# A change to a kernel

A Trainium2 kernel in raw Bass. Each change is traced through the code before it is run; then its result is given, and at the end why.

## The inputs

From the reference program:

~~~python
D_MODEL = 1024
BATCH = 1
SEQ = 512
DEPTH = 2
N_MIXERS = 4
HEAD_DIM = 64
GROUP_WIDTH = D_MODEL // N_MIXERS
GROUP_HEADS = GROUP_WIDTH // HEAD_DIM
DIFF_DIM = HEAD_DIM // 2
ROPE_THETA = 10000.0
Q_BLOCK = 128
GDN_CHUNK = 64
CONV_K = 4
D_FF = ((8 * D_MODEL // 3 + 255) // 256) * 256
RWKV_DECAY_LORA = 64
RWKV_A_LORA = 64
RWKV_V_LORA = 32
RWKV_G_LORA = 160
N_MOD = 9
EPS = 1e-6
LNX_EPS = 64e-5
SPLIT_SIZES = (
    3 * GROUP_WIDTH,
    3 * GROUP_WIDTH,
    3 * GROUP_WIDTH,
    GROUP_HEADS, GROUP_HEADS, GROUP_WIDTH,
    GROUP_WIDTH, GROUP_WIDTH, GROUP_WIDTH,
    RWKV_DECAY_LORA, RWKV_A_LORA, RWKV_G_LORA,
)
RWKV_START = 9 * GROUP_WIDTH + 2 * GROUP_HEADS + GROUP_WIDTH
kernel_name = "hybrid_parallel_heads_diff_stick_gdn_rwkv7_macaron_adaln"
~~~

The reference program's inputs, by name, type and shape:

~~~text
x: float32 [1, 512, 1024]
c: float32 [1, 1024]
ada_w: float32 [2, 1024, 9216]
ada_b: float32 [2, 9216]
norm_g: float32 [2, 3, 1024]
ffn_w13: float32 [2, 2, 1024, 5632]
ffn_w2: float32 [2, 2, 2816, 1024]
w_in: float32 [2, 1024, 3624]
w_out: float32 [2, 1024, 1024]
diff_qk_g: float32 [2, 2, 32]
diff_lambda: float32 [2, 4, 32]
diff_subln_g: float32 [2, 64]
gdn_conv_w: float32 [2, 4, 768]
gdn_a_log: float32 [2, 4]
gdn_dt_bias: float32 [2, 4]
gdn_norm_g: float32 [2, 64]
rwkv_mu: float32 [2, 1056]
rwkv_w0: float32 [2, 256]
rwkv_w_up: float32 [2, 64, 256]
rwkv_a0: float32 [2, 256]
rwkv_a_up: float32 [2, 64, 256]
rwkv_g_up: float32 [2, 160, 256]
rwkv_k_k: float32 [2, 256]
rwkv_k_a: float32 [2, 256]
rwkv_r_k: float32 [2, 4, 64]
rwkv_lnx_w: float32 [2, 256]
rwkv_lnx_b: float32 [2, 256]
rwkv_vmix_down: float32 [1, 1024, 32]
rwkv_vmix_mu: float32 [1, 32]
rwkv_v0: float32 [1, 256]
rwkv_vmix_up: float32 [1, 32, 256]
~~~

## The kernel

This version passes the check below. Parts that the changes do not touch are left out, as marked.

~~~python
from contextlib import ExitStack
import math
import numpy as np
import concourse.bass as bass
from concourse import mybir
F32 = mybir.dt.float32
ALU = mybir.AluOpType
ACT = mybir.ActivationFunctionType
AX = mybir.AxisListType
D, S, L = 1024, 512, 2
P = 128
KT = D // P
F = ((8 * D // 3 + 255) // 256) * 256
FT = F // P
# ... lines 15 to 20 left out
FH = FT // 2
ADA = 9 * D // 256
ADA_FIRST = 2 * D // 256
# ... lines 24 to 37 left out
for _name, _n in [("ident", 128), ("ones", 128), ("group32", 128), ("group64", 128), ("rot", 128),
# ... lines 39 to 41 left out
                  ("sel_beta", 256), ("sel_head", 512), ("reset", 512), ("eps", 1), ("lnx_eps", 1), ("one", 1)]:
# ... lines 43 to 62 left out
def constants():
# ... lines 64 to 69 left out
    put("ones", np.ones((P, P)))
# ... lines 71 to 85 left out
    put("neg_ones", -np.ones((P, P)))
# ... lines 87 to 99 left out
    put("eps", np.full((P, 1), EPS))
    put("lnx_eps", np.full((P, 1), LNX_EPS))
    put("one", np.ones((P, 1)))
# ... lines 103 to 107 left out
def trunk(nc, x_t, cond, params, lora, consts, rope_t, w_ada_start, w_ada_next, w_ada, w_13, w_2, w_proj, w_out, out_t):
    with ExitStack() as ctx:
# ... lines 110 to 122 left out
        h = sb("h", P, KT, S)
        xn = sb("xn", P, KT, S)
        x_lo = sb("x_lo", P, KT, S, dt=F32R, over=address["xn"])
        area = sb("area", P, 54, S)
        area_r = sb("area_r", P, 54, S, dt=F32R, over=address["area"])
        x_hi = area_r[:, X_HI:X_HI + KT, :]
        cst = sb("cst", P, NCONST)
        par = sb("par", P, NPARAM)
        rs = sb("rs", P, S)
        acc = sb("acc", P, 2, 256)
        condc = sb("condc", P, KT)
        mod = sb("mod", P, 72)
# ... lines 135 to 147 left out
        def sem(name):
            for a, b in (("ffn1_", "ffn_"), ("ffn2_", "ffn_"), ("mix_", "proj_"), ("dq_", "r_")):
                name = name.replace(a, b)
            if name not in signals:
                signals[name] = ctx.enter_context(nc.semaphore(name))
            return signals[name]
        def const(name, n=128, at=0, rows=P):
            a = CONSTS[name] + at
            return cst[0:rows, a:a + n]
# ... lines 157 to 159 left out
        def unit(u, a=0, b=S, r0=0, r1=P):
            return area[r0:r1, u, a:b]
        def units(u, n, k, w):
            return area[:, u:u + n, :].rearrange("p u s -> p (u s)").rearrange("p (k w) -> p k w", w=w)
        def bank(b, a=0, e=512, r0=0, r1=P):
            return ps[r0:r1, b, a:e]
# ... lines 166 to 178 left out
        class Weights:
# ... lines 180 to 194 left out
                eng.wait_ge(loaded[n % RING], 16 * (n // RING + 1))
                return ring[:, n % RING, 0:stream[n][1]]
            def high(self, act, stage, i, used, count):
                w = self.arrived(act, stage, "w", i)
                if i >= 2:
                    act.wait_ge(sem(used), count)
                act.activation(w_hi[:, i % 2, 0:w.shape[1]], w, ACT.Copy).then_inc(sem(f"{stage}_hi"), 1)
            def low(self, dve, stage, i):
                n = self.place(stage, "w", i)
                cols = stream[n][1]
                dve.wait_ge(sem(f"{stage}_hi"), i + 1)
                dve.tensor_tensor(w_lo[:, i % 2, 0:cols], ring[:, n % RING, 0:cols],
                                  w_hi[:, i % 2, 0:cols].bitcast(F32), ALU.subtract).then_inc(sem(f"{stage}_lo"), 1)
            def take(self, pe, stage, i):
                pe.wait_ge(sem(f"{stage}_lo"), i + 1)
                return w_hi[:, i % 2, :], w_lo[:, i % 2, :]
        def ada_signals(stage):
            return [f"{stage}_part", f"{stage}_acc", f"{stage}_ada"]
        def ada_sum(dve, stage, i, w=None):
            if w is None:
                w = weights.arrived(dve, stage, "a", i)
            if i >= 2:
                dve.wait_ge(sem(f"{stage}_ada"), i - 1)
            for k in range(KT):
                if k:
                    dve.wait_ge(sem(f"{stage}_part"), (KT - 1) * i + k)
                    ins = dve.scalar_tensor_tensor(out=acc[:, i % 2, :], in0=w[:, k * 256:k * 256 + 256],
                                                   scalar=condc[:, k:k + 1], in1=acc[:, i % 2, :],
                                                   op0=ALU.mult, op1=ALU.add)
                else:
                    ins = dve.tensor_scalar(acc[:, i % 2, :], w[:, 0:256], condc[:, 0:1], None, ALU.mult)
                ins.then_inc(sem(f"{stage}_part" if k < KT - 1 else f"{stage}_acc"), 1)
        def ada_columns(pe, stage, i, b, j):
            pe.wait_ge(sem(f"{stage}_acc"), i + 1)
            for e in range(2):
# ... lines 230 to 235 stand in the diff
            for k, ((wh, wl), (xh, xl)) in enumerate(terms):
                if ready:
                    pe.wait_ge(sem(ready), k // tiles + 1)
                for a, b in ((wh, xh), (wh, xl), (wl, xh)):
                    mm = pe.matmul(out, a, b, start=(i == 0), stop=(i == n - 1))
                    i += 1
            return mm
        order = []
        weights = Weights()
        previous = []
        def zero_previous(block, names):
            old = list(previous)
            previous.clear()
            previous.extend(names)
            for n in names:
                sem(n)
            @block.gpsimd
            def _(pool):
# ... lines 254 to 286 stand in the diff
        def modulation_dve(dve):
            link = in_order(dve, sem("mod_dve"))
            dve.wait_ge(sem("par_in"), 16)
            dl = prm("dlam", 0, 128).rearrange("p (a b d) -> p a b d", a=2, b=2)
            link(dve.tensor_tensor(lamt[:, 0:64].rearrange("p (a d) -> p a d", a=2),
                                   dl[:, :, 0, :], dl[:, :, 1, :], ALU.mult))
            link(dve.tensor_reduce(lamt[:, 64:66], lamt[:, 0:64].rearrange("p (a d) -> p a d", a=2),
                                   AX.X, ALU.add))
            link(dve.tensor_tensor(mod[:, 0:16], bank(4, 0, 16), prm("ada_b", 0, 16), ALU.add))
            norm_factor(dve, 0)
            dve.tensor_tensor(subg[:, :], prm("subln"), prm("one_minus"), ALU.mult)
            dve.wait_ge(sem("mod_exp"), 1)
            link(dve.tensor_tensor(lam[:, 2:3], lam[:, 0:1], lam[:, 1:2], ALU.subtract))
            link(dve.tensor_tensor(lam[:, 3:4], lam[:, 2:3], prm("lam_init"), ALU.add))
        def norm_factor(dve, n):
# ... lines 302 to 338 stand in the diff
                if k:
                    j = k - 1
                    dve.wait_ge(sem(f"{stage}_xhi"), j + 1)
                    dve.scalar_tensor_tensor(out=x_lo[:, j, :], in0=xn[:, j, :], scalar=mod[:, n * 24 + j:n * 24 + j + 1],
                                             in1=x_hi[:, j, :].bitcast(F32), op0=ALU.add, op1=ALU.subtract)\
                        .then_inc(sem(f"{stage}_xlo"), 1)
        def x_parts(k):
            return x_hi[:, k, :], x_lo[:, k, :]
        def ffn(n, stage, ada):
            n_ada = ADA - ADA_FIRST if ada else ADA_FIRST
            n_w = FT + 2 * KT
            def freed(i):
                return (f"{stage}_gate_up", i + 1) if i < FT else (f"{stage}_down", i - FT + 1)
            def part(w, f):
# ... lines 353 to 359 stand in the diff
                        sp.dma_start(par[:, :], params_l).then_inc(sem("par_in"), 16)
# ... lines 361 to 367 stand in the diff
                        while done < min(upto, n_ada):
                            if ada:
                                ada_columns(pe, stage, done, 4 if done < 4 else 5, 2 * (ADA_FIRST + done))
                            else:
                                ada_columns(pe, stage, done, 4, 2 * done)
                            done += 1
                    for f in range(FT):
                        w = weights.take(pe, stage, f)
                        if f >= 2:
                            pe.wait_ge(sem(f"{stage}_mul"), f - 1)
                        for up in range(2):
                            mm = product(pe, bank(2 * (f % 2) + up),
                                         [(part(w, 2 * k + up), x_parts(k)) for k in range(KT)],
                                         f"{stage}_xlo" if f + up == 0 else None)
                        mm.then_inc(sem(f"{stage}_gate_up"), 1)
                        columns(f)
                    pe.wait_ge(sem(f"{stage}_act_lo"), FT)
                    for i in range(2 * KT):
                        d, second = divmod(i, 2)
                        w = weights.take(pe, stage, FT + i)
                        if d >= 2 and not second:
                            pe.wait_ge(sem(f"{stage}_h"), d - 1)
                        for f in range(FH):
                            g = second * FH + f
                            for c, (a, b) in enumerate(((0, 1), (0, 0), (1, 1))):
                                mm = pe.matmul(bank(6 + d % 2), w[a][:, f * 128:f * 128 + 128], area_r[:, b * FT + g, :],
# ... lines 394 to 399 stand in the diff
                    for f in range(FT):
                        act.wait_ge(sem(f"{stage}_gate_up"), f + 1)
                        act.activation(unit(f), bank(2 * (f % 2)), ACT.Silu).then_inc(sem(f"{stage}_silu"), 1)
# ... lines 403 to 410 stand in the diff
                    def ada_next():
                        nonlocal done
                        if done < n_ada:
                            ada_sum(dve, stage, done)
                            done += 1
                    norm_dve(dve, n, stage)
                    for f in range(FT):
                        dve.wait_ge(sem(f"{stage}_silu"), f + 1)
                        dve.tensor_tensor(unit(f), bank(2 * (f % 2) + 1), unit(f), ALU.mult).then_inc(sem(f"{stage}_mul"), 1)
                        weights.low(dve, stage, f + 2)
                        dve.wait_ge(sem(f"{stage}_act_hi"), f + 1)
                        dve.tensor_tensor(area_r[:, f, :], unit(f), area_r[:, FT + f, :].bitcast(F32), ALU.subtract)\
                            .then_inc(sem(f"{stage}_act_lo"), 1)
                        ada_next()
                    if ada:
                        dve.wait_ge(sem(f"{stage}_ada"), 4)
                        dve.tensor_tensor(mod[:, 16:24], bank(4, 16, 24), prm("ada_b", 16, 8), ALU.add)\
                            .then_inc(sem(f"{stage}_mod"), 1)
                        dve.wait_ge(sem(f"{stage}_mod"), 1)
                        dve.tensor_scalar(half[:, 0:8], mod[:, 16:24], 0.5, None, ALU.mult).then_inc(sem(f"{stage}_mod"), 1)
                        dve.wait_ge(sem(f"{stage}_mod"), 2)
                    for i in range(FT + 2, n_w + 2):
                        if i < n_w:
                            weights.low(dve, stage, i)
                        ada_next()
                        d, second = divmod(i - FT - 2, 2)
                        if second:
                            residual_dve(dve, n, d, (f"{stage}_down", 2 * d + 2), f"{stage}_h")
                    if ada:
                        dve.wait_ge(sem(f"{stage}_ada"), n_ada)
                        dve.tensor_tensor(mod[:, 24:72], bank(5, 24, 72), prm("ada_b", 24, 48), ALU.add)\
                            .then_inc(sem(f"{stage}_mod"), 1)
                        dve.wait_ge(sem(f"{stage}_mod"), 3)
                        norm_factor(dve, 1)
                        norm_factor(dve, 2)
                        dve.tensor_copy(half[:, 8:16], mod[:, 40:48])
                        dve.tensor_scalar(half[:, 16:24], mod[:, 64:72], 0.5, None, ALU.mult)
# ... lines 448 to 452 left out
            for i in tiles_:
                last = dve.tensor_scalar(unit(CONV + i), unit(GDN_IN + i), prm("conv", 18 + i), None, ALU.mult)
            link(last)
            for back in range(1, 4):
                for i in tiles_:
                    last = dve.scalar_tensor_tensor(
                        out=unit(CONV + i, back, S), in0=unit(GDN_IN + i, 0, S - back),
                        scalar=prm("conv", (3 - back) * 6 + i), in1=unit(CONV + i, back, S), op0=ALU.mult, op1=ALU.add)
                    if back == 3:
                        last.then_inc(sem("conv_done"), 1)
                if back < 3:
                    link(last)
        def shift(dve, link, tiles_):
            for i in tiles_:
                r = 64 if i == 8 else P
                y, d = R_ + i, SHIFT + i % 2
                dve.tensor_tensor(unit(d, 1, S, 0, r), unit(y, 0, S - 1, 0, r), unit(y, 1, S, 0, r), ALU.subtract)
                last = dve.tensor_scalar(unit(d, 0, 1, 0, r), unit(y, 0, 1, 0, r), -1.0, None, ALU.mult)
            link(last)
            for i in tiles_:
                r = 64 if i == 8 else P
                y, d = R_ + i, SHIFT + i % 2
                last = dve.scalar_tensor_tensor(out=unit(y, 0, S, 0, r), in0=unit(d, 0, S, 0, r),
                                                scalar=prm("mu", i, 1, 0, r), in1=unit(y, 0, S, 0, r),
                                                op0=ALU.mult, op1=ALU.add)
            link(last)
        def projection():
            n_u = len(W_IN_UNITS)
            with nc.Block(no_gpsimd_drain=True) as block:
                zero_previous(block, norm_signals("proj") + ["proj_hi", "proj_lo", "proj_done", "proj_copied_act",
                                                             "proj_copied_dve", "conv_dve", "conv_done", "conv_silu",
                                                             "shift_dve"])
                @block.sync
                def _(sp):
# ... lines 487 to 493 stand in the diff
                        if u >= 4:
                            pe.wait_ge(sem("proj_copied_dve" if u % 2 else "proj_copied_act"), (u - 4) // 2 + 1)
                        product(pe, bank(u % 4),
                                [(tuple(x[:, k * 256 + u % 2 * 128:k * 256 + u % 2 * 128 + 128] for x in w), x_parts(k))
                                 for k in range(KT)], None if u else "proj_xlo").then_inc(sem("proj_done"), 1)
                @block.scalar
                def _(act):
                    norm_act(act, 1, "proj")
                    for u in range(0, n_u, 2):
                        act.wait_ge(sem("proj_done"), u + 1)
                        act.activation(unit(u), bank(u % 4), ACT.Copy).then_inc(sem("proj_copied_act"), 1)
                        if u // 2 + 2 < n_u // 2:
                            weights.high(act, "proj", u // 2 + 2, "proj_done", u + 2)
                        if GDN_IN + 2 <= u < GDN_IN + 8:
                            for i in (u - GDN_IN - 2, u - GDN_IN - 1):
                                act.wait_ge(sem("conv_done"), i + 1)
                                act.activation(unit(GDN_IN + i), unit(CONV + i), ACT.Silu).then_inc(sem("conv_silu"), 1)
                @block.vector
                def _(dve):
                    conv_link, shift_link = in_order(dve, sem("conv_dve")), in_order(dve, sem("shift_dve"))
                    norm_dve(dve, 1, "proj")
                    for u in range(1, n_u, 2):
                        if u // 2 + 2 < n_u // 2:
                            weights.low(dve, "proj", u // 2 + 2)
                        dve.wait_ge(sem("proj_done"), u + 1)
                        dve.tensor_copy(unit(u), bank(u % 4)).then_inc(sem("proj_copied_dve"), 1)
                        dve.wait_ge(sem("proj_copied_dve"), u // 2 + 1)
                        dve.wait_ge(sem("proj_copied_act"), u // 2 + 1)
                        here = [v for v in (u - 1, u)]
                        if GDN_IN <= u < GDN_IN + 6:
                            convolve(dve, conv_link, [v - GDN_IN for v in here])
                        here = [v - R_ for v in here if v >= R_]
                        if here:
                            shift(dve, shift_link, here)
        def diff_attention():
# ... lines 529 to 531 left out
            scale = 32 ** -0.5
# ... lines 533 to 536 left out
            with nc.Block(no_gpsimd_drain=True) as block:
                zero_previous(block, ["dq_sq", "dq_ss", "dq_ln", "dq_rs", "dq_scaled", "dq_rot", "dq_dve",
# ... lines 539 to 542 left out
                def _(sp):
                    sp.dma_start(area[:, ROPE:ROPE + 2, :], rope_t).then_inc(sem("rope_in"), 16)
                @block.tensor
                def _(pe):
# ... lines 547 to 562 left out
                    def scores(i):
                        hh, q = divmod(i, TT)
# ... lines 565 to 576 left out
                    def turn(i):
                        hh, q = divmod(i, TT)
# ... lines 579 to 585 left out
                    def value(i):
                        hh, q = divmod(i, TT)
# ... lines 588 to 607 left out
                def _(act):
                    for u in range(4):
                        act.wait_ge(sem("dq_ss"), u + 1)
                        act.activation(unit(RS + u), bank(u), ACT.Ln, bias=const("eps", 1), scale=1.0 / 32)\
                            .then_inc(sem("dq_ln"), 1)
                    for u in range(4):
                        act.wait_ge(sem("dq_ln"), u + 1)
                        act.activation(unit(RS + u), unit(RS + u), ACT.Exp, scale=-0.5).then_inc(sem("dq_rs"), 1)
# ... lines 616 to 619 left out
                    for i in range(n_it + 2):
                        if i < n_it:
                            hh, q = divmod(i, TT)
# ... lines 623 to 626 left out
                            for c in range(2):
                                s = 8 * (i % DEPTH) + c
                                act.activation(unit(PR + 2 * (i % DEPTH) + c, 0, n), bank(2 * (i % DEPTH) + c, 0, n), ACT.Exp,
                                               bias=st[:, s + 2:s + 3], scale=scale, accum_out=st[:, s + 4:s + 5])\
# ... lines 631 to 639 left out
                    for p in range(2):
                        act.wait_ge(sem("do_ss"), p + 1)
                        act.activation(unit(RS + p), bank(p), ACT.Ln, bias=const("eps", 1), scale=1.0 / 64)\
                            .then_inc(sem("do_ln"), 1)
                    for p in range(2):
                        act.wait_ge(sem("do_ln"), p + 1)
                        act.activation(unit(RS + p), unit(RS + p), ACT.Exp, scale=-0.5).then_inc(sem("do_rs"), 1)
                @block.vector
                def _(dve):
# ... lines 649 to 667 left out
                    for i in range(n_it + 1):
                        if i < n_it:
# ... lines 670 to 675 left out
                            dve.tensor_scalar(st[:, s + 2:s + 4], st[:, s:s + 2], -scale, None, ALU.mult)\
# ... lines 677 to 689 left out
                        if i in (n_it // 2 + 3, n_it):
                            p = i // n_it
                            dve.wait_ge(sem("d_pv"), n_it // 2 * (p + 1))
                            dve.tensor_copy(xn[:, p, :], bank(7)).then_inc(sem("d_o"), 1)
                            dve.wait_ge(sem("d_o"), 2 * p + 1)
                            dve.tensor_tensor(unit(SQ + p), xn[:, p, :], xn[:, p, :], ALU.mult).then_inc(sem("d_o"), 1)
                    for p in range(2):
                        dve.wait_ge(sem("do_rs"), p + 1)
                        dve.scalar_tensor_tensor(out=xn[:, p, :], in0=xn[:, p, :], scalar=subg[:, 0:1],
                                                 in1=unit(RS + p), op0=ALU.mult, op1=ALU.mult)
        def stick_breaking():
# ... lines 701 to 713 left out
            with nc.Block(no_gpsimd_drain=True) as block:
                zero_previous(block, ["s_q", "sv_t", "sv_nat", "s_z", "s_sp", "s_l0", "s_l", "s_arg", "s_a",
# ... lines 716 to 765 left out
                def _(act):
# ... lines 767 to 771 left out
                    for i in range(NH + 2):
# ... lines 773 to 780 left out
                        if i < NH:
# ... lines 782 to 787 left out
                            for step in range(1, 3):
                                for k in range(N_U):
                                    act.wait_ge(sem("s_sp"), 3 * N_U * i + N_U * (step - 1) + k + 1)
                                    t = whole(TMP, i, k)
                                    if step == 1:
                                        ins = act.activation(t, t, ACT.Exp, scale=-1.0)
                                    else:
                                        ins = act.activation(t, t, ACT.Ln, bias=const("one", 1))
                                    ins.then_inc(sem("s_sp"), 1)
                @block.vector
                def _(dve):
# ... lines 799 to 813 left out
                    for p in range(2):
                        dve.wait_ge(sem("s_pv"), 2 * p + 2)
                        dve.tensor_copy(xn[:, 2 + p, :], bank(6 + p))
        def gdn_prepare():
            SQ, RS, EG, RB, GG, GDIF = FREE, FREE + 4, FREE + 8, FREE + 10, FREE + 11, FREE + 12
            with nc.Block(no_gpsimd_drain=True) as block:
                zero_previous(block, ["g_x", "g_sp", "g_rows", "g_sq", "g_ss", "g_ln", "g_rs",
# ... lines 821 to 825 left out
                def _(sp):
                    sp.dma_start(area[:, LORA_U:LORA_U + 2, :].rearrange("p u s -> p (u s)")[:, 0:NLORA],
                                 of(lora).rearrange("l p n -> (l p) n")).then_inc(sem("lora_in"), 16)
                    sp.wait_ge(sem("lora_in"), 16)
# ... lines 830 to 854 left out
                def _(act):
# ... lines 856 to 860 left out
                    act.activation(gg, gg, ACT.Exp, scale=-1.0).then_inc(sem("g_sp"), 1)
                    act.activation(nea[0:8, :], prm("a_log", 0, 1, 0, 8), ACT.Exp).then_inc(sem("g_sp"), 1)
                    act.wait_ge(sem("g_sp"), 3)
                    act.activation(gg, gg, ACT.Ln, bias=const("one", 1, 0, 8)).then_inc(sem("g_sp"), 1)
# ... lines 865 to 870 left out
                    for u in range(4):
                        act.wait_ge(sem("g_ss"), u + 1)
                        act.activation(unit(RS + u), bank(u), ACT.Ln, bias=const("eps", 1)).then_inc(sem("g_ln"), 1)
                    for u in range(4):
                        act.wait_ge(sem("g_ln"), u + 1)
                        act.activation(unit(RS + u), unit(RS + u), ACT.Exp, scale=-0.5).then_inc(sem("g_rs"), 1)
# ... lines 877 to 919 left out
        def rwkv_prepare():
# ... lines 921 to 923 left out
            with nc.Block(no_gpsimd_drain=True) as block:
                zero_previous(block, ["r_sig", "r_lora", "r_gates", "r_lw", "r_dve", "r_sq", "r_ss",
# ... lines 926 to 962 left out
                def _(act):
# ... lines 964 to 967 left out
                    for u, b, c in ((30, 0, "w0"), (32, 2, "a0"), (34, 6, "v0")):
                        for p in range(2):
                            act.activation(unit(u + p), bank(b + p), ACT.Sigmoid, bias=prm(c, p)).then_inc(sem("r_gates"), 1)
                    for p in range(2):
                        act.activation(unit(R_GATE + p), bank(4 + p), ACT.Copy).then_inc(sem("r_gates"), 1)
                    for p in range(2):
                        act.wait_ge(sem("r_ss"), p + 1)
                        act.activation(unit(44 + p), bank(p), ACT.Ln, bias=const("eps", 1)).then_inc(sem("r_ln"), 1)
                    for p in range(2):
                        act.wait_ge(sem("r_ln"), p + 1)
                        act.activation(unit(44 + p), unit(44 + p), ACT.Exp, scale=-0.5).then_inc(sem("r_rs"), 1)
# ... lines 979 to 981 left out
                    act.activation(two(46), two(34), ACT.Exp, scale=-1.0).then_inc(sem("r_e"), 1)
# ... lines 983 to 1043 left out
        def delta_rules():
# ... lines 1045 to 1081 left out
            with nc.Block(no_gpsimd_drain=True) as block:
                zero_previous(block, ["c_init", "c_decay", "c_dif", "c_exp", "c_mask", "c_mats", "c_evac",
# ... lines 1084 to 1087 left out
                def _(pe):
# ... lines 1089 to 1148 left out
                    def right_sides(t):
                        pe.wait_ge(sem("c_zc"), t + 1)
                        pe.wait_ge(sem("c_xa"), x_sum(t, LEVELS - 1, 1))
                        for i in range(8):
                            mixer, hh = divmod(i, 4)
# ... lines 1154 to 1156 left out
                        for i in range(8):
                            mixer, hh = divmod(i, 4)
# ... lines 1159 to 1172 left out
                    def scan_y(c):
                        t, cp = divmod(c, 2)
# ... lines 1175 to 1179 left out
                        for mp in range(4):
                            mixer, pair = divmod(mp, 2)
# ... lines 1182 to 1193 left out
                        for mp in range(4):
                            mixer, pair = divmod(mp, 2)
# ... lines 1196 to 1219 left out
                def _(act):
                    def copy_y(c):
                        act.wait_ge(sem("c_y"), c + 1)
                        act.activation(xn[:, 4:8, 64 * c:64 * c + 64], b8(5)[:, 0:4, :], ACT.Copy)\
# ... lines 1224 to 1261 left out
                def _(dve):
                    def scan_u(c):
                        t, cp = divmod(c, 2)
# ... lines 1265 to 1300 left out
                            dve.tensor_tensor(nt[:, c:d, :], b4(g)[:, 2:4, :], strict, ALU.mult)
                            dve.tensor_tensor(qt[:, b:c, :], b4(2 + g)[:, 0:2, :], di[:, a:a + 2, :], ALU.mult)
                            dve.tensor_tensor(qt[:, c:d, :], b4(2 + g)[:, 2:4, :], incl, ALU.mult)\
                                .then_inc(sem("c_evac"), 1)
                        dve.wait_ge(sem("c_late"), t + 1)
                        for g in range(2):
                            dve.tensor_tensor(aak[:, 2 * g:2 * g + 2, :], b4(6 + g)[:, 0:2, :], strict, ALU.mult)
                            last = dve.tensor_tensor(qrk[:, 2 * g:2 * g + 2, :], b4(6 + g)[:, 2:4, :], incl, ALU.mult)
                        last.then_inc(sem("c_late_evac"), 1)
                        for s in range(LEVELS):
                            if s == 0:
                                for g in range(2):
                                    dve.wait_ge(sem("c_ns"), 2 * LEVELS * t + g + 1)
                                    dve.tensor_tensor(xt_bd[:, 4 * g:4 * g + 4, :], nss[0][:, 4 * g:4 * g + 4, :],
                                                      ident4, ALU.add).then_inc(sem("c_xa"), 1)
                                for g in range(2):
                                    dve.wait_ge(sem("c_w"), 2 * LEVELS * t + g + 1)
                                    dve.tensor_tensor(x_bd[:, 4 * g:4 * g + 4, :], b4(g), ident4, ALU.add)\
                                        .then_inc(sem("c_xa"), 1)
                                continue
                            if t and s in (1, 3):
                                scan_u(2 * (t - 1) + s // 2)
                            for g in range(2):
                                last = s == LEVELS - 1
                                for xt in ((True,) if last else (False, True)):
                                    dve.wait_ge(sem("c_xp"), x_prod(t, s, g, xt and not last))
                                    a = bd4(xt_bd if xt else x_bd, g)
                                    dve.tensor_tensor(a, a, bank((6 if xt else 2) + g), ALU.add).then_inc(sem("c_xa"), 1)
                            if t and s in (1, 3):
                                scan_t(2 * (t - 1) + s // 2)
                    for c in (2 * TT - 2, 2 * TT - 1):
                        scan_u(c)
                        scan_t(c)
        def mix_out():
# ... lines 1335 to 1341 stand in the diff
                @block.tensor
                def _(pe):
                    for p in range(2):
                        mm = pe.matmul(bank(4 + p), const("group64"), xn[:, 6 + p, :], start=True, stop=True)
                    mm.then_inc(sem("m_mean"), 1)
                    for u in range(4):
                        pe.wait_ge(sem("m_sq"), u + 1)
                        pe.matmul(bank(u), const("group64"), unit(SQ + u), start=True, stop=True).then_inc(sem("m_ss"), 1)
                    for d in range(KT):
                        if d % 2 == 0:
                            w = weights.take(pe, "mix", d // 2)
                        if d >= 2:
                            pe.wait_ge(sem("mix_added"), d - 1)
# ... lines 1355 to 1360 stand in the diff
                        weights.high(act, "mix", i, "", 0)
                    for q in range(2):
                        act.activation(x_hi[:, 2 * q:2 * q + 2, :], xn[:, 2 * q:2 * q + 2, :], ACT.Copy)\
                            .then_inc(sem("m_xhi"), 1)
                    for u in range(4):
                        act.wait_ge(sem("m_ss"), u + 1)
                        act.activation(unit(RS + u), bank(u), ACT.Ln, scale=1.0 / 64,
                                       bias=const("eps" if u < 2 else "lnx_eps", 1)).then_inc(sem("m_ln"), 1)
                    for u in range(4):
                        act.wait_ge(sem("m_ln"), u + 1)
                        act.activation(unit(RS + u), unit(RS + u), ACT.Exp, scale=-0.5).then_inc(sem("m_rs"), 1)
                    for q in (2, 3):
# ... lines 1373 to 1380 stand in the diff
                    def low_part(q):
                        dve.wait_ge(sem("m_xhi"), q + 1)
                        dve.tensor_tensor(x_lo[:, 2 * q:2 * q + 2, :], xn[:, 2 * q:2 * q + 2, :],
                                          x_hi[:, 2 * q:2 * q + 2, :].bitcast(F32), ALU.subtract).then_inc(sem("m_xlo"), 1)
                    for p in range(2):
                        dve.tensor_tensor(unit(SQ + p), xn[:, 4 + p, :], xn[:, 4 + p, :], ALU.mult).then_inc(sem("m_sq"), 1)
                    dve.wait_ge(sem("m_mean"), 1)
                    for p in range(2):
                        dve.scalar_tensor_tensor(out=xn[:, 6 + p, :], in0=bank(4 + p), scalar=-1.0 / 64, in1=xn[:, 6 + p, :],
                                                 op0=ALU.mult, op1=ALU.add).then_inc(sem("m_dev"), 1)
                    dve.wait_ge(sem("m_dev"), 2)
                    for p in range(2):
                        dve.tensor_tensor(unit(SQ + 2 + p), xn[:, 6 + p, :], xn[:, 6 + p, :], ALU.mult).then_inc(sem("m_sq"), 1)
                    for i in range(2):
                        weights.low(dve, "mix", i)
                    for q in range(2):
                        low_part(q)
                    for u in range(4):
                        dve.wait_ge(sem("m_rs"), u + 1)
                        last = dve.scalar_tensor_tensor(out=xn[:, 4 + u, :], in0=xn[:, 4 + u, :],
                                                        scalar=prm("gdn_g") if u < 2 else prm("lnx_w", u - 2),
                                                        in1=unit(RS + u), op0=ALU.mult, op1=ALU.mult)
                    link(last)
                    dve.tensor_tensor(xn[:, 4:6, :], xn[:, 4:6, :], area[:, GATE:GATE + 2, :], ALU.mult)\
                        .then_inc(sem("m_ready"), 1)
                    for p in range(2):
                        last = dve.scalar_tensor_tensor(out=xn[:, 6 + p, :], in0=xn[:, 6 + p, :], scalar=prm("lnx_b", p),
                                                        in1=unit(BONUS + p), op0=ALU.add, op1=ALU.add)
                    link(last)
                    dve.tensor_tensor(xn[:, 6:8, :], xn[:, 6:8, :], area[:, R_GATE:R_GATE + 2, :], ALU.mult)\
                        .then_inc(sem("m_ready"), 1)
                    for q in (2, 3):
                        low_part(q)
                    for d in range(KT):
                        if d % 2 == 0 and d // 2 + 2 < 4:
                            weights.low(dve, "mix", d // 2 + 2)
                        residual_dve(dve, 1, d, ("mix_done", d + 1), "mix_added")
        tri_keep = const("tri_keep")
        with nc.Fori(0, L) as layer:
            def of(a):
                return a[bass.ds(layer, 1)]
            params_l = of(params).rearrange("l p n -> (l p) n")
            def blocks(stage, kind, array, *index):
                for i in range(array.shape[1 + len(index)]):
                    a = of(array)
                    for x in (*index, i):
                        a = a[:, x]
                    yield (stage, kind), (a.rearrange("l p n -> (l p) n"), array.shape[-1])
            def streamed(blocks_):
                for (stage, kind), block in blocks_:
                    order.append((stage, kind, sum(o[:2] == (stage, kind) for o in order)))
                    stream.append(block)
            def beside(product_blocks, stage, array):
                rest = [((stage, "a"), b) for _, b in blocks("", "", array)]
                return (x for i, b in enumerate(product_blocks) for x in [b, *rest[i - 2:i - 1 if i >= 2 else 0]])
            streamed(beside([*blocks("ffn1", "w", w_13, 0), *blocks("ffn1", "w", w_2, 0)], "ffn1", w_ada))
            streamed(blocks("proj", "w", w_proj))
            streamed(blocks("mix", "w", w_out))
            streamed(beside([*blocks("ffn2", "w", w_13, 1), *blocks("ffn2", "w", w_2, 1)], "ffn2", w_ada_next))
            ffn(0, "ffn1", True)
            projection()
            diff_attention()
            stick_breaking()
            gdn_prepare()
            rwkv_prepare()
            delta_rules()
            mix_out()
            ffn(2, "ffn2", False)
            with nc.Block(no_gpsimd_drain=True) as block:
                zero_previous(block, [])
                @block.vector
                def _(dve):
                    for s in loaded:
                        dve.sem_clear(s)
        with nc.Block() as block:
            @block.sync
            def _(sp):
                sp.dma_start(out_t, h[:, :, :]).then_inc(sem("stored"), 16)
                sp.wait_ge(sem("stored"), 16)
def pack(inputs):
# ... lines 1461 to 1467 left out
    x_t = np.ascontiguousarray(f["x"][0].T.reshape(KT, P, S).transpose(1, 0, 2))
    cond = np.ascontiguousarray(f["c"][0].reshape(KT, P).T)
# ... lines 1470 to 1472 left out
    w13 = f["ffn_w13"].reshape(L, 2, D, 2, FT, P).transpose(0, 1, 2, 4, 3, 5).reshape(L, 2, D, 2 * F)
    w_13 = blocks(w13, 256)
    w_2 = blocks(f["ffn_w2"].reshape(L, 2, 2, F // 2, D), P)
    w_2 = np.ascontiguousarray(w_2.transpose(0, 1, 3, 2, 4, 5).reshape(L, 2, 2 * KT, P, FH * P))
    w_in = np.zeros((L, D, len(W_IN_UNITS) * P), np.float32)
# ... lines 1478 to 1518 left out
    return {"x_t": x_t, "cond": cond, "params": par, "lora": lora, "consts": constants(), "rope_t": rope(),
            "w_ada_start": w_ada_start, "w_ada_next": w_ada_next, "w_ada": w_ada, "w_13": w_13,
            "w_2": w_2, "w_proj": w_proj, "w_out": w_out}
def kernel(**inputs):
# ... lines 1523 to 1527 left out
    out = nc.dram_tensor("out_t", (P, KT, S), F32, kind="ExternalOutput").ap()
# ... lines 1529 to 1531 left out
    return np.ascontiguousarray(got.transpose(1, 0, 2).reshape(D, S).T.reshape(1, S, D))
~~~

## The check

Each version is built for the chip and then run in the instruction-level simulator with its race detector on. The run must end, and the outputs must be finite and agree with the reference within bounds. A version can fail by a data race, a semaphore race, a deadlock, NaN or inf, wrong values, a read of memory that it has not written, or a refusal by the build. The simulator fills memory that was never written with NaN and refuses most reads of bytes that still belong to an earlier tile. The race detector takes semaphore waits and drains, with what follows from them, as order. Queue order serves between TensorE's matmuls and transposes, except in the row-tile case below; on another engine it does not order a compute instruction's write after an earlier compute instruction's read, whatever the distance. It also counts as data races, when nothing orders them, two engines on one PSUM bank and 32-partition quadrant, reads included; two matmuls from different row tiles of one tiling mode into one bank and quadrant; and two Pool instructions in which different Q7 cores both read or both write the same 16 partitions, the cores being counted from each operand's start partition. A wait on an engine's compute instruction covers its earlier compute instructions. Most reads of SBUF or PSUM bytes last written under another tensor's name are refused, padding included.

## Change 1, to the kernel above

~~~diff
--- before.py
+++ after.py
@@ -230,6 +230,11 @@
                 mm = pe.matmul(bank(b, j + e, j + e + 1), acc[:, i % 2, e * 128:e * 128 + 128], const("ones", 1),
                                start=True, stop=True)
             mm.then_inc(sem(f"{stage}_ada"), 1)
+        def square(act, stage, k, out):
+            act.activation(out, h[:, k, :], ACT.Square).then_inc(sem(f"{stage}_sq"), 1)
+        def square_sum(pe, stage, k, squares):
+            pe.wait_ge(sem(f"{stage}_sq"), k + 1)
+            pe.matmul(bank(0), const("ones"), squares, start=(k == 0), stop=(k == KT - 1))
         def product(pe, out, terms, ready=None, tiles=1):
             n = 3 * len(terms)
             i = 0
@@ -254,33 +259,40 @@
                 for n in old:
                     pool.sem_clear(sem(n))
         with nc.Block(no_gpsimd_drain=True) as block:
-            zero_previous(block, ["start_in", "start_done", "start_c", "start_x"] + [f"start_w{i}" for i in range(4)] + ada_signals("start"))
+            zero_previous(block, ["start_in", "start_done", "start_c", "start_x", "start_sq"] + [f"start_w{i}" for i in range(4)] + ada_signals("start"))
             @block.sync
             def _(sp):
                 sp.dma_start(condc[:, :], cond).then_inc(sem("start_in"), 16)
                 for i in range(ADA_FIRST):
                     sp.dma_start(area[:, 4 * i:4 * i + 4, :].rearrange("p u s -> p (u s)"), w_ada_start[i])\
-                        .then_inc(sem(f"start_w{i // 2}"), 16)
-                    if i == 0:
+                        .then_inc(sem("start_w0" if i == 0 else f"start_w{1 + i // 3}"), 16)
+                    if i == 1:
                         sp.dma_start(cst[:, :], consts).then_inc(sem("start_c"), 16)
-                sp.dma_start(h[:, :, :], x_t).then_inc(sem("start_x"), 16)
+                    if i == 5:
+                        sp.dma_start(h[:, :, :], x_t).then_inc(sem("start_x"), 16)
                 sp.wait_ge(sem("start_x"), 16)
             @block.scalar
             def _(act):
                 act.wait_ge(sem("start_in"), 16)
                 act.activation(condc[:, :], condc[:, :], ACT.Silu).then_inc(sem("start_done"), 1)
+                act.wait_ge(sem("start_x"), 16)
+                for k in range(KT):
+                    square(act, "start", k, xn[:, k, :])
             @block.vector
             def _(dve):
                 dve.memset(area[:, V_FIRST:V_FIRST + 2, :], 0.0)
                 dve.wait_ge(sem("start_done"), 1)
                 for i in range(ADA_FIRST):
-                    dve.wait_ge(sem(f"start_w{i // 2}"), 32)
+                    dve.wait_ge(sem("start_w0" if i == 0 else f"start_w{1 + i // 3}"),
+                                16 if i == 0 else (32, 48, 32)[i // 3])
                     ada_sum(dve, "start", i, area[:, 4 * i:4 * i + 4, :].rearrange("p u s -> p (u s)"))
             @block.tensor
             def _(pe):
                 pe.wait_ge(sem("start_c"), 16)
                 for i in range(ADA_FIRST):
                     ada_columns(pe, "start", i, 4, 2 * i)
+                for k in range(KT):
+                    square_sum(pe, "start", k, xn[:, k, :])
         def modulation_act(act):
             act.wait_ge(sem("mod_dve"), 2)
             act.activation(lam[:, 0:2], lamt[:, 64:66], ACT.Exp).then_inc(sem("mod_exp"), 1)
@@ -302,37 +314,28 @@
             return dve.scalar_tensor_tensor(out=nscale[:, n * 8:n * 8 + 8], in0=mod[:, n * 24 + 8:n * 24 + 16],
                                             scalar=1.0, in1=prm("norm_g", n * 8, 8), op0=ALU.add, op1=ALU.mult)
         def norm_signals(stage):
-            return [f"{stage}_{s}" for s in ("sq", "sqa", "ss", "rstd", "xs", "xhi", "xlo")]
-        def norm_pe(pe, stage):
-            for k in range(KT):
-                pe.wait_ge(sem(f"{stage}_sq" if k % 2 else f"{stage}_sqa"), k // 2 + 1)
-                mm = pe.matmul(bank(6), const("ones"), xn[:, k, :], start=(k == 0), stop=(k == KT - 1))
-            mm.then_inc(sem(f"{stage}_ss"), 1)
+            return [f"{stage}_{s}" for s in ("rstd", "xs", "xhi", "xlo")]
         def norm_act(act, n, stage):
-            for k in range(0, KT, 2):
-                act.activation(xn[:, k, :], h[:, k, :], ACT.Square).then_inc(sem(f"{stage}_sqa"), 1)
-            for i in range(2):
-                weights.high(act, stage, i, "", 0)
             if n == 0:
                 modulation_act(act)
-            act.wait_ge(sem(f"{stage}_ss"), 1)
-            act.activation(rs[:, :], bank(6), ACT.Ln, bias=const("eps", 1), scale=1.0 / D)\
+            act.activation(rs[:, :], bank(0), ACT.Ln, bias=const("eps", 1), scale=1.0 / D)\
                 .then_inc(sem(f"{stage}_rstd"), 1)
             act.wait_ge(sem(f"{stage}_rstd"), 1)
             act.activation(rs[:, :], rs[:, :], ACT.Exp, scale=-0.5).then_inc(sem(f"{stage}_rstd"), 1)
+            for i in range(2):
+                weights.high(act, stage, i, "", 0)
             for k in range(KT):
                 act.wait_ge(sem(f"{stage}_xs"), k + 1)
                 act.activation(x_hi[:, k, :], xn[:, k, :], ACT.Identity, bias=mod[:, n * 24 + k:n * 24 + k + 1])\
                     .then_inc(sem(f"{stage}_xhi"), 1)
         def norm_dve(dve, n, stage):
-            for k in range(1, KT, 2):
-                dve.tensor_tensor(xn[:, k, :], h[:, k, :], h[:, k, :], ALU.mult).then_inc(sem(f"{stage}_sq"), 1)
-            for i in range(2):
-                weights.low(dve, stage, i)
             if n == 0:
                 modulation_dve(dve)
             dve.wait_ge(sem(f"{stage}_rstd"), 2)
             for k in range(KT + 1):
+                if k == 2:
+                    for i in range(2):
+                        weights.low(dve, stage, i)
                 if k < KT:
                     dve.scalar_tensor_tensor(out=xn[:, k, :], in0=h[:, k, :], scalar=nscale[:, n * 8 + k:n * 8 + k + 1],
                                              in1=rs[:, :], op0=ALU.mult, op1=ALU.mult).then_inc(sem(f"{stage}_xs"), 1)
@@ -353,7 +356,7 @@
                 return tuple(x[:, f * 128:f * 128 + 128] for x in w)
             with nc.Block(no_gpsimd_drain=True) as block:
                 zero_previous(block, norm_signals(stage) + ada_signals(stage) + (["par_in", "mod_dve", "mod_exp"] if ada else []) + [
-                    f"{stage}_{x}" for x in ("hi", "lo", "gate_up", "silu", "mul", "act_hi", "act_lo", "down", "h", "mod")])
+                    f"{stage}_{x}" for x in ("hi", "lo", "gate_up", "silu", "mul", "act_hi", "act_lo", "down", "h", "mod", "sq")])
                 @block.sync
                 def _(sp):
                     if ada:
@@ -361,7 +364,6 @@
                     weights.load(sp, stage)
                 @block.tensor
                 def _(pe):
-                    norm_pe(pe, stage)
                     done = 0
                     def columns(upto):
                         nonlocal done
@@ -394,6 +396,9 @@
                                                start=(g == 0 and c == 0), stop=(g == FT - 1 and c == 2))
                         mm.then_inc(sem(f"{stage}_down"), 1)
                         columns(FT + i - 1)
+                        if i >= 2 and not second:
+                            square_sum(pe, stage, d - 1, xn[:, d - 1, :])
+                    square_sum(pe, stage, KT - 1, xn[:, KT - 1, :])
                 @block.scalar
                 def _(act):
                     norm_act(act, n, stage)
@@ -403,8 +408,13 @@
                         weights.high(act, stage, f + 2, *freed(f))
                         act.wait_ge(sem(f"{stage}_mul"), f + 1)
                         act.activation(area_r[:, FT + f, :], unit(f), ACT.Copy).then_inc(sem(f"{stage}_act_hi"), 1)
-                    for i in range(FT + 2, n_w):
-                        weights.high(act, stage, i, *freed(i - 2))
+                    for i in range(FT + 2, n_w + 2):
+                        if i < n_w:
+                            weights.high(act, stage, i, *freed(i - 2))
+                        d, second = divmod(i - FT - 2, 2)
+                        if second:
+                            act.wait_ge(sem(f"{stage}_h"), d + 1)
+                            square(act, stage, d, xn[:, d, :])
                 @block.vector
                 def _(dve):
                     done = 0
@@ -487,7 +497,6 @@
                     weights.load(sp, "proj")
                 @block.tensor
                 def _(pe):
-                    norm_pe(pe, "proj")
                     for u in range(n_u):
                         if u % 2 == 0:
                             w = weights.take(pe, "proj", u // 2)
@@ -1335,7 +1344,7 @@
             SQ, RS = 30, 34
             with nc.Block(no_gpsimd_drain=True) as block:
                 zero_previous(block, ["m_mean", "m_dev", "m_sq", "m_ss", "m_ln", "m_rs", "m_dve", "m_ready",
-                                      "mix_done", "mix_added", "mix_hi", "mix_lo", "m_xhi", "m_xlo"])
+                                      "mix_done", "mix_added", "mix_hi", "mix_lo", "mix_sq", "m_xhi", "m_xlo"])
                 @block.sync
                 def _(sp):
                     weights.load(sp, "mix")
@@ -1355,6 +1364,9 @@
                         product(pe, bank(6 + d % 2),
                                 [(tuple(x[:, k * 256 + d % 2 * 128:k * 256 + d % 2 * 128 + 128] for x in w), x_parts(k))
                                  for k in range(KT)], None if d else "m_xlo", 2).then_inc(sem("mix_done"), 1)
+                        if d:
+                            square_sum(pe, "mix", d - 1, unit(30 + (d - 1) % 2))
+                    square_sum(pe, "mix", KT - 1, unit(31))
                 @block.scalar
                 def _(act):
                     for i in range(2):
@@ -1373,8 +1385,13 @@
                         act.wait_ge(sem("m_ready"), q - 1)
                         act.activation(x_hi[:, 2 * q:2 * q + 2, :], xn[:, 2 * q:2 * q + 2, :], ACT.Copy)\
                             .then_inc(sem("m_xhi"), 1)
-                    for i in range(2, 4):
-                        weights.high(act, "mix", i, "mix_done", 2 * i - 2)
+                    for d in range(KT):
+                        if d % 2 and d // 2 + 2 < 4:
+                            weights.high(act, "mix", d // 2 + 2, "mix_done", d + 1)
+                        act.wait_ge(sem("mix_added"), d + 1)
+                        if d >= 2:
+                            act.wait_ge(sem("mix_done"), d)
+                        square(act, "mix", d, unit(30 + d % 2))
                 @block.vector
                 def _(dve):
                     link = in_order(dve, sem("m_dve"))
~~~

### Trace

1. The hunks in order.
   - New helpers `square` (ACT writes `out`, increments `{stage}_sq`) and `square_sum` (PE waits `_sq` k+1, accumulates into bank 0).
   - Start block: new `start_sq`; `start_w` grouping altered; `cst` and `h` loads moved; squares to `xn[:, k]`, sums to bank 0.
   - `norm_signals`, `norm_pe`, `norm_act`, `norm_dve`: sums removed, Ln reads bank 0, `weights.high` moved after Exp, `weights.low` moved to k == 2.
   - `ffn`: `sq` signal added, `norm_pe` gone, PE sums in the down loop, ACT loop extended to n_w + 2 with squares into `xn[:, d]`.
   - `projection`: `norm_pe` gone.
   - `mix_out`: `mix_sq` added, PE sums from `unit(30)` and `unit(31)`, ACT loop rewritten around `weights.high` and `square`.

2. Start block weight counts. i=0 adds 16 to `start_w0`; i=1,2 add 32 to `start_w1`; i=3,4,5 add 48 to `start_w2`; i=6,7 add 32 to `start_w3`. The waits are 16 for i=0, then `(32, 48, 32)[i // 3]`: i=1 gives 32, i=4 gives 48, i=7 gives 32. Each wait asks for the full total, so DMAs sharing a semaphore cannot satisfy it early. This matches the Trainium skill's DMA page, where only the full increments mean all data landed.

3. Start squares. ACT waits `start_x` 16 before reading `h`. PE has waited `start_c` before using `const("ones")`, and `square_sum` waits `start_sq` 1 through 8 before each `xn[:, k]`. The eight fp32 matmuls write bank 0, start at k=0 and stop at k=7; the ada columns use bank 4, so their start flags touch another bank. The Trainium skill's PSUM page limits the cleared bits to one bank. Closed.

4. Does the new Ln read of bank 0 race with the first gate matmul? Ln increments `_rstd` to 1 and Exp to 2; DVE waits `{stage}_rstd` 2 before `_xs`, and PE's first product waits `_xlo` 1, which follows `_xs` and `_xhi`. The read is therefore ordered before PE writes bank 0. In `projection` the same chain goes through `proj_xlo`. The preceding block's sum and this Ln are separated by the block end, on which the passing code already relies for `h`.

5. Moved weight conversions. ACT does high(0), high(1) after Exp and before waiting `_xs` 1. DVE issues xs 0 and 1, at k=1 waits `_xhi` 1, and at k=2 waits `_hi` 1 and 2. ACT reaches `_hi` 2 without help from DVE's loop over k. No cycle.

6. FFN down loop, FT=22, n_w=38. Could the extended ACT loop block DVE? At i=24 ACT does high(24), waiting down 1; remainder 0, no square. At i=25 it does high(25), waiting down 2, then waits `_h` 1. DVE at i=25 does low(25) on hi 26, which ACT already issued, then ada_next, then residual 0 on down 2. High(i) precedes the h wait in the same trip, so DVE is served. At i=38 and 39 no high remains; i=39 gives d=7 and h 8.

7. Ada coupling there. DVE at i=25 runs sum 23, needing ada 22; PE does `columns(22)` at its i=1, before sum(0) at i=2. A middle trip: residual 2 sits at DVE i=29, after sum 27, which needs ada 26; PE has done `columns(26)` at i=5, before `square_sum` 2 at i=6. Closed. For ffn2, n_ada is 8 and ends early.

8. FFN memory. `xn` shares bytes with `x_lo`. Squares start after `_h` 1, which follows down 2, and down matmuls come after every gate product on PE. Bank 0's last Silu read precedes `_act_lo` 22, which PE waited. The final `square_sum` 7 waits `_sq` 8 from ACT i=39. Written and read under the same name `xn`. Ordered.

9. `mix_out` buffer reuse. Square d overwrites the unit read by `square_sum` d-2. PE order is product d-1, sum d-2, product d. `mix_done` d covers only product d-1, which precedes sum d-2, so that wait alone falls short. But `mix_added` d+1 follows `residual_dve(dve, 1, d, ("mix_done", d + 1), "mix_added")`, so product d is complete, and a wait on it covers sum d-2. The suspicion of a race is refuted by the `mix_added` wait.

10. `mix_out` ACT order against DVE. The prologue gives `mix_hi` = 2. The old ACT code then ran high(2) waiting only `mix_done` 2. The new loop's d=0 trip: `if d % 2 and ...` is false, so no high; `act.wait_ge(sem("mix_added"), 1)` comes next. High(2) stands in the d=1 trip, behind that wait.

11. DVE, unchanged by the diff, at d=0: `if d % 2 == 0 and d // 2 + 2 < 4` is true, so `weights.low(dve, "mix", 2)` executes `dve.wait_ge(sem("mix_hi"), 3)`. Only afterwards does `residual_dve` for d=0 run, the instruction that first raises `mix_added`.

12. Can anything else satisfy either wait? `sem` maps `mix_hi` onto `proj_hi`, and the projection's names are cleared through `zero_previous` in the block after it, so `mix_hi` is 2 here. `mix_added` becomes `proj_added`, which `projection` does not list and no printed line there increments. ACT's only third `_hi` increment is high(2). PE finishes products 0 and 1 (`mix_done` 2), then waits `mix_sq` 1 for sum 0, which ACT has not issued. ACT waits DVE, DVE waits ACT, PE waits ACT: a closed cycle on every schedule.

13. Weighing. The start, norm and FFN changes close by their waits. The cycle in `mix_out` at d=0 is certain in the first layer: ACT waits for `mix_added` 1 while DVE waits for `mix_hi` 3. No race found comes before it. The body of `residual_dve` and the load waits are left out, but DVE is stuck before the former. The forecast is a hang.

Verdict before the run: it deadlocks (chance of passing: 3 in 100).

### Result

The version deadlocked.

~~~text
DeadlockException: Deadlock detected!
simulate(): machine quiescent with 20 timeline(s) still parked — deadlock:
  core 0 I-10950: parked on SemWait { wait: SyncWait { sync_type: semaphore, id: 140, ant_name: Some("proj_lo"), wait_mode: sem_ge_imm, wait_value: Some(3), wait_reg: None }, receive_overhead_ns: 0 }
  core 0 I-7912: parked on SemWait { wait: SyncWait { sync_type: semaphore, id: 246, ant_name: Some("proj_sq"), wait_mode: sem_ge_imm, wait_value: Some(1), wait_reg: None }, receive_overhead_ns: 29 }
  core 0 I-8109: parked on SemWait { wait: SyncWait { sync_type: semaphore, id: 245, ant_name: Some("proj_added"), wait_mode: sem_ge_imm, wait_value: Some(1), wait_reg: None }, receive_overhead_ns: 8 }
  core 0 I-8173: parked on SemWait { wait: SyncWait { sync_type: semaphore, id: 139, ant_name: Some("proj_hi"), wait_mode: sem_ge_imm, wait_value: Some(3), wait_reg: None }, receive_overhead_ns: 7 }
[cut]
~~~

## Trying a fix

Steps 10 to 12 found this fault. In the cut message, `proj_hi` 3 is DVE's wait in `weights.low`, `proj_added` 1 ACT's, and `proj_sq` 1 PE's; `proj_lo` 3 is likely the loader's. High(2) must precede ACT's first `mix_added` wait.

~~~diff
--- before.py
+++ after.py
@@ -1387,6 +1387,6 @@
                             .then_inc(sem("m_xhi"), 1)
                     for d in range(KT):
-                        if d % 2 and d // 2 + 2 < 4:
-                            weights.high(act, "mix", d // 2 + 2, "mix_done", d + 1)
+                        if d % 2 == 0 and d // 2 + 2 < 4:
+                            weights.high(act, "mix", d // 2 + 2, "mix_done", d + 2)
                         act.wait_ge(sem("mix_added"), d + 1)
                         if d >= 2:
~~~

High(2) and high(3) move to trips 0 and 2, before the `mix_added` waits, but still wait `mix_done` 2 and 4. PE reaches those counts before sums 0 and 2, so `low` and the residuals can proceed without a new cycle. Buffer reuse keeps its order. The remaining risk is a race or wrong value, hidden so far, in the later FFN, the second layer or a left-out line; the closed waits make a pass likely. Chance of passing: 88 in 100.

The patched version passed the check.

The run confirms that issuing high(2) and high(3) in trips 0 and 2 cures the fault; it was not run on a chip. No part of the change is given up. The cause's "must precede" is too strong: moving DVE's `weights.low` calls behind the residuals of each pair would also open the cycle. Its `proj_lo` reading guesses at left-out lines. No hunk was tested alone.

## Why change 1 failed

The rule comes from the code: each engine runs its queue in order, so an operand's producer must not stand behind a wait whose release needs a consumer of that operand. In the passing kernel, ACT ran `weights.high(act, "mix", i, "mix_done", 2 * i - 2)` with no `mix_added` wait. A chip would hang too; the Trainium skill's page on debugging hangs names unsatisfiable semaphore waits as a cause.

The trace in hindsight. Steps 10 to 12 decided it, and they hold. Step 9's reasoning that `mix_added` d+1 covers sum d-2 follows from the code, and the patched run agrees with it. From d = 4 on, the `mix_done` waits that ACT has passed reach only product d-1, which PE runs before sum d-2, so only `mix_added` covers that sum. The patched version leaves the start, norm and FFN changes of steps 2 to 8 as they were, so the check accepts them together. Step 4 leaned on the ordering at the block end, and steps 9 and 11 on `residual_dve`, whose body is left out.

To carry over. When a wait on another engine's result is added to a loop that also produces that engine's operands, step both loops together, trip by trip, and check that each operand is issued before the wait whose release depends on it.
